# Two-layer conditioned transformer with attention, long convolution, retention and MLPs

A Trainium2 kernel in Tile, and a series of changes to it. Each change is traced through the code, then its result is given.

The kernel keeps the residual stream `self.res` in SBUF and runs an even layer and an odd layer, each followed by an MLP, and then a final norm. At the start of the even layer, `start_loads` brings the conditioning weights and the first projection weights in through the `raw`, `c2`, `pt`, `x0`, `hr` and `hi` tags, while `start` forms the norm, the modulation of each `kt`, the Hyena filter layers and the first projections. Projections split each operand into high and low F32R parts and add three products in PSUM, where the tags `m`, `a`, `d` and `n` have 3, 3, 1 and 1 slots. In `start`, `tc.manual_schedule` keeps PE, Activation, DVE and SP in code order. Tile's recorded reads and writes order the engines against each other and release each slot after the last access to its tile.

## The inputs

The reference program's inputs, by name, type and shape:

~~~text
x: float32 [1, 256, 1024]
c: float32 [1, 1024]
ctx: float32 [1, 256, 1024]
c_ctx: float32 [1024]
ada_w: float32 [2, 1024, 6144]
ada_b: float32 [2, 6144]
norm_mix_g: float32 [2, 1024]
norm_mlp_g: float32 [2, 1024]
mlp_w1: float32 [2, 1024, 4096]
mlp_w2: float32 [2, 4096, 1024]
ev_w_in: float32 [1, 1024, 2304]
ev_w_out: float32 [1, 1024, 1024]
hy_conv_w: float32 [1, 3, 1536]
hy_conv_b: float32 [1, 1536]
hy_w1: float32 [1, 33, 64]
hy_b1: float32 [1, 64]
hy_w2: float32 [1, 64, 64]
hy_b2: float32 [1, 64]
hy_w3: float32 [1, 64, 1024]
hy_freq: float32 [1, 64]
hy_decay: float32 [1, 2, 512]
hy_bias: float32 [1, 512]
attn_sink: float32 [1, 8]
od_w_in: float32 [1, 1024, 8192]
od_w_out: float32 [1, 2048, 1024]
ret_log_rate: float32 [1, 2, 4]
final_g: float32 [1024]
~~~

## The kernel

This version passes the check below. Parts that the changes do not touch are left out, as marked.

~~~python
import math
from contextlib import nullcontext
import numpy as np
import concourse.bass as bass
import concourse.tile as tile
from concourse import mybir
F32 = mybir.dt.float32
F32R = mybir.dt.float32r
BF16 = mybir.dt.bfloat16
AF = mybir.ActivationFunctionType
ALU = mybir.AluOpType
AX = mybir.AxisListType
P = 128
D = 1024
KT = 8
SEQ = 256
TOK = 512
D_FF = 4096
EPS = 1e-6
GRID_W = 64
HY = 512
NFREQ = 256
NEG = -1e30
TWO_PI = 2.0 * math.pi
MAGIC = 1.5 * 2.0**23
RET_HEADS = 4
MLP1_TAGS = ((("qh", "ql"), ("kh0", "kl0")), (("kh1", "kl1"), ("vh", "vl")))
PRIO = 400
NORM_PRIO = 700
START_PRIO = 2000
T2_MLP, T2_EVEN, T2_ODD = 8, 8, 6
EVEN_MORE = 1
ORDER = (0, 4, 1, 5, 2, 3)
SLOT0 = (2, 2, 2)
SLOTS = ((1, 1, 1, 1, 0, 2), (1, 1, 1, 1, 1, 1), (1, 1, 1, 1, 1, 1), (1, 1, 1, 2, 1, 1))
SPREAD2 = 2
SH_A, SC_A, G_A, SH_M, SC_M, G_M = range(6)
PAR = {}
# ... lines 39 to 46 left out
N_PAR = _n
CST = {}
# ... lines 49 to 52 left out
N_CST = _n
def unit_list():
    u = []
    def a(name, kts, c0):
        u.append((name, tuple(kts), tuple(range(c0, c0 + 128))))
    def b(name, cols, js=range(4)):
        for j in js:
            u.append((name, (2 * j, 2 * j + 1), tuple(cols)))
    def mlp(layer):
        def w1(g):
            if g == 0:
                b(f"w1_{layer}", range(512))
            for m in range(4 if g == 0 else 0, 8):
                a(f"w1_{layer}", range(8), g * 1024 + m * 128)
        def w2(g):
            for m in range(8):
                a(f"w2_{layer}", range(8 * g, 8 * g + 8), m * 128)
# ... lines 70 to 75 left out
    def qcols(t):
        return [*range(iq + 64 * t, iq + 64 * t + 64), *range(iq + 64 * (4 + t), iq + 64 * (4 + t) + 64)]
# ... lines 78 to 99 left out
def od_out_units(u, hd):
    for mp in range(4):
        u.append(("od_out", tuple(range(4 * hd, 4 * hd + 4)), tuple(range(256 * mp, 256 * mp + 256))))
class Build:
    def __init__(self, tc, I, out, dbg=None):
        self.tc, self.nc, self.I, self.out, self.dbg = tc, tc.nc, I, out, dbg
        nc = self.nc
        self.V, self.S, self.G, self.PE = nc.vector, nc.scalar, nc.gpsimd, nc.tensor
        self.queue, self.los = [], []
        self.engines = {mybir.EngineType.PE, mybir.EngineType.Activation, mybir.EngineType.DVE}
        self.n_units = len(unit_list())
        self.unit_made = 0
    def dump(self, name, ap):
        if self.dbg is not None and name in self.dbg:
            self.nc.sync.dma_start(self.dbg[name], ap)
    def mm(self, o, lhsT, rhs, start, stop):
        return self.PE.matmul(o, lhsT=lhsT, rhs=rhs, start=start, stop=stop)
    def mm3(self, o, lhs, rhs, first, last):
        (lh, ll), (rh, rl) = lhs, rhs
        self.mm(o, lh, rh, first, False)
        self.mm(o, lh, rl, False, False)
        self.last_mm = self.mm(o, ll, rh, False, last).ins
    def tt(self, o, a, b, op, eng=None):
        return (eng or self.V).tensor_tensor(o, a, b, op=op)
    def lo(self, o, x, hi, eng=None):
        return self.tt(o, x, hi.bitcast(F32), ALU.subtract, eng)
    def psm(self):
        return self.ps.tile([P, 512], F32, tag="m", name="psm", bufs=3)
    def psa(self):
        return self.ps.tile([P, 512], F32, tag="a", name="psa", bufs=3)
    def four(self):
        return [self.psm(), self.psm(), self.psm(), self.psa()]
    def psd(self):
        return self.ps.tile([P, 512], F32, tag="d", name="psd", bufs=1)
    def psn(self):
        return self.ps.tile([P, 512], F32, tag="n", name="psn", bufs=1)
    def t2(self, n=512):
        return self.tmp2.tile([P, n], F32, tag="t2", name="t2", bufs=self.n_t2)
    def nq(self):
        return self.tmp.tile([P, 512], F32, tag="nq", name="nq", bufs=4)
    def raw(self, src):
        t = self.wp.tile([P, 1024], F32, tag="raw", name="raw", bufs=5)
        self.last_dma = self.nc.sync.dma_start(t, src).ins
        return t
    def unit_raw(self):
        src = self.raw(self.I["w"][self.unit_made])
        self.unit_made += 1
        return src
    def make_unit(self, src=None):
        with self.tc.high_priority(PRIO):
            src = src or self.unit_raw()
            hi = self.wp.tile([P, 1024], F32R, tag="wh", name="wh", bufs=3)
            lo = self.wp.tile([P, 1024], F32R, tag="wl", name="wl", bufs=3)
            self.S.copy(hi, src)
            self.lo(lo, src, hi)
        return hi, lo
    def make_ahead(self):
        if self.unit_made < self.n_units:
            self.queue.append(self.make_unit())
    def unit(self, ahead=2):
        while len(self.queue) < ahead and self.unit_made < self.n_units:
            self.queue.append(self.make_unit())
        return self.queue.pop(0)
    def ada_mm(self, ps, kt, j, n, rhs):
        self.PE.matmul(
            ps[32 * j : 32 * j + 32, 0:n], lhsT=self.csil[:, kt, :], rhs=rhs,
            start=kt == 0, stop=kt == 7, tile_position=(0, 32 * j),
        )
    def ada_out(self, layer, ps, n, runs):
        sb = self.tmp.tile([P, n], F32, tag="ad", name="ad", bufs=1)
# ... lines 170 to 186 left out
    def first_mm(self, kt):
        ps = self.psd()
        for s in range(4):
            for j in range(4):
                c = 512 * (s % 2) + P * j
                self.PE.matmul(
                    ps[32 * j : 32 * j + 32, 0:P], lhsT=self.csil[:, s + 4 * (j // 2), :], rhs=self.first_in[kt][s // 2][c // 512][:, c % 512 : c % 512 + P],
                    start=s == 0, stop=s == 3, tile_position=(0, 32 * j),
                )
        return ps
    def first_copy(self, ps):
        sb = self.tmp.tile([P, P], F32, tag="ad", name="ad", bufs=1)
        self.S.copy(sb, ps[:, 0:P])
        return sb
    def first_turn(self, ps, sb):
        self.mm(ps[:, 0:4], sb, self.cst[:, CST["sel"][0] : CST["sel"][1]], True, True)
    def first_mod(self, ps, kt):
        m = self.mod[0][:, SH_A : SC_A + 1, kt]
        p0 = PAR["ada_b0"][0]
        bias = self.par[:, p0 : p0 + 16].rearrange("p (v k) -> p v k", v=2)[:, :, kt : kt + 1].to_broadcast([P, 2, 2])
        self.tt(m, ps[:, 0:4].rearrange("p (v i) -> p v i", v=2), bias, ALU.add)
        g0 = PAR["mix_g0"][0] + kt
        c = self.mod[0][:, SC_A, kt]
        self.V.tensor_scalar(c, c, 1.0, self.par[:, g0 : g0 + 1], op0=ALU.add, op1=ALU.mult)
# ... lines 211 to 222 left out
    def ada_rows(self, layer, vec, n):
        for kt in range(KT):
            src = self.raw(self.I["adat"][layer, vec, kt])
            for i in range(n):
                junk = self.tmp2.tile([P, 1024], F32, tag="ac", name="ac", bufs=2)
# ... lines 228 to 239 left out
    def more(self, n=1):
        for _ in range(n):
            while self.adas:
                try:
                    if next(self.adas[0]):
                        return
                    break
                except StopIteration:
                    self.adas.pop(0)
    def all_adas(self):
        while self.adas:
            self.more()
    def square(self, kt, g):
        sq = self.nq()
        self.S.activation(sq[:, g], self.res[:, kt, g], AF.Square)
        return sq
    def sums(self, T, n):
        acc = self.nq()
        g = slice(0, T)
        first = self.square(0, g)
        for kt in range(1, n):
            sq = self.square(kt, g)
            self.tt(acc[:, g], (first if kt == 1 else acc)[:, g], sq[:, g], ALU.add)
        return acc
    def rstd(self, acc, n, g, psr):
        rs = self.rstd_first(acc, n, g)
        self.across(rs, (g.stop - g.start) // P, psr[:, g], self.nq())
        return psr[:, g]
    def rstd_first(self, acc, n, g):
        return self.inv_sqrt(self.rstd_sums(self.rstd_parts(acc, n, g), g), (g.stop - g.start) // P, D)
    def rstd_parts(self, acc, n, g):
        for kt in range(n, KT - 1):
            sq = self.square(kt, g)
            self.tt(acc[:, g], acc[:, g], sq[:, g], ALU.add)
        return [acc] + ([self.square(KT - 1, g)] if n < KT else [])
    def rstd_sums(self, parts, g, ps=None):
        nt = (g.stop - g.start) // P
        ps = self.psa() if ps is None else ps
        for i, x in enumerate(parts):
            for t in range(nt):
                ts = slice(g.start + t * P, g.start + t * P + P)
                self.mm(ps[:, 2 * t : 2 * t + 2], x[:, ts], self.ones[:, 0:2], i == 0 and t == 0, i == len(parts) - 1 and t == nt - 1)
        return ps[:, 0 : 2 * nt].rearrange("p (t x) -> p t x", x=2)[:, :, 0]
    def across(self, rs, n, ps, dg):
        self.mm(ps, self.ones, self.diagonal(rs, n, dg), True, True)
    def diagonal(self, rs, n, dg):
        dg = dg[:, : n * P]
        self.tt(
            dg.rearrange("p (t j) -> p t j", t=n),
            self.ident.unsqueeze(1).to_broadcast([P, n, P]),
            rs.unsqueeze(2).to_broadcast([P, n, P]), ALU.mult,
        )
        return dg
    def inv_sqrt(self, x, n, count, eps=EPS):
        V = self.V
        r, a = (self.small.tile([P, 4], F32, tag=f"nw{i}", name="nw")[:, :n] for i in range(2))
        if eps:
            self.S.activation(r, x, AF.Abs_reciprocal_sqrt, bias=self.eps, scale=1.0 / count)
        else:
            self.S.activation(r, x, AF.Sqrt, bias=0.0, scale=1.0 / count)
            V.reciprocal(r, r)
        V.scalar_tensor_tensor(a, r, -0.5 / count, r, op0=ALU.mult, op1=ALU.mult)
        V.scalar_tensor_tensor(a, x, count * eps, a, op0=ALU.add, op1=ALU.mult)
        V.scalar_tensor_tensor(r, a, 1.5, r, op0=ALU.add, op1=ALU.mult)
        return r
    def modulated(self, layer, sh, sc, psr, h, kts, g, new):
        mod = self.mod[layer]
        parts = []
        for kt in kts:
            t = new()
            for i in range(2):
                s = slice(max(g.start, SEQ * i), min(g.stop, SEQ * i + SEQ))
                if s.start < s.stop:
                    parts.append((kt, t, s, mod[:, sc, kt, i : i + 1], mod[:, sh, kt, i : i + 1]))
        for kt, t, s, a, b in parts:
            r = psr[:, s.start - g.start : s.stop - g.start]
            self.V.scalar_tensor_tensor(t[:, s], self.res[:, kt, s], a, r, op0=ALU.mult, op1=ALU.mult)
            self.last_act = self.S.activation(h[kt][0][:, s], t[:, s], AF.Identity, bias=b).ins
            self.los.append((h[kt], t, s, b))
            self.lows(2)
    def lows(self, lag=0):
        while len(self.los) > lag:
            h, t, s, b = self.los.pop(0)
            self.last_lo = self.V.scalar_tensor_tensor(h[1][:, s], t[:, s], b, h[0][:, s].bitcast(F32), op0=ALU.add, op1=ALU.subtract).ins
    def norm_late(self, layer, sh, sc, h, part):
# ... lines 325 to 339 left out
        with self.tc.manual_schedule(engines={mybir.EngineType.PE}):
# ... lines 341 to 348 left out
            self.rms = self.tmp2.tile([P, SEQ + 2], F32, tag="diff", name="rms", bufs=1)
            with self.tc.high_priority(NORM_PRIO):
                self.S.copy(self.rms, ps[:, : SEQ + 2])
    def norm_proj(self, layer, sh, sc, h, part):
        lat, ctx = slice(0, SEQ), slice(SEQ, TOK)
        acc, both, late = self.begun
        prio = lambda: self.tc.high_priority(NORM_PRIO)
        def mod(g, *kts, flush=False):
            with prio():
                self.modulated(layer, sh, sc, both if g is lat else other, h, kts, g, self.nq if flush else self.t2)
                if flush:
                    self.lows()
# ... lines 361 to 392 left out
    def split(self, pool, tag, src, n):
        hi = pool.tile([P, n], F32R, tag=tag, name="hi")
        lo = pool.tile([P, n], F32R, tag=tag, name="lo")
        self.S.copy(hi, src)
        self.lo(lo, src, hi)
        return hi, lo
    def add_res(self, ps, layer, vec, m, g):
        for i in range(2):
            s = slice(max(g.start, SEQ * i), min(g.stop, SEQ * i + SEQ))
            if s.start < s.stop:
                r = self.res[:, m, s]
                self.V.scalar_tensor_tensor(r, ps[:, s], self.mod[layer][:, vec, m, i : i + 1], r, op0=ALU.mult, op1=ALU.add)
# ... lines 405 to 420 left out
    def proj_k(self, h, pss, kts, first, last, u=None, x0=0, ms=range(4)):
        wh, wl = u or self.unit()
        for x, kt in enumerate(kts):
            for m in ms:
                c = (x + x0) * 512 + m * 128
                self.mm3(pss[m], (wh[:, c : c + 128], wl[:, c : c + 128]), h[kt], first and x == 0, last and x == len(kts) - 1)
    def proj_a(self, h, T, ps=None, u=None, g=None, kts=range(8), first=0, last=7):
        ps = self.psm() if ps is None else ps
        wh, wl = u or self.unit()
        g = g or slice(0, T)
        for kt in kts:
            c = kt * 128
            self.mm3(ps[:, g], (wh[:, c : c + 128], wl[:, c : c + 128]), (h[kt][0][:, g], h[kt][1][:, g]), kt == first, kt == last)
        return ps
# ... lines 435 to 461 left out
    def mlp(self, layer, T, spread=0, pool=None):
        tc = self.tc
        with nullcontext(pool) if pool else tc.tile_pool(name="mlp", bufs=1, reuse_waits="tile") as pool:
            if layer == 0:
                self.tmp2, self.n_t2 = pool, T2_MLP
                self.cond = pool.tile([P, 2, 1024], F32, tag="cond", name="cond")
                self.nc.sync.dma_start(self.cond, self.I["ccrow"])
            TW = T if layer == 0 else T + 2
# ... lines 470 to 482 left out
            def evac(g, m, ps):
                if m == 0:
                    tags = [("hh", "hl")] * 2 if layer == 0 else MLP1_TAGS[g % 2]
                    hid[g] = [[pool.tile([P, 4 * T], F32R, tag=x, name="hid", bufs=1 if layer else 4) for x in pair] for pair in tags]
# ... lines 487 to 495 left out
                def rest():
                    if layer:
                        self.S.activation(q[:, :T], q[:, :T], AF.Relu, bias=q[:, T : T + 1])
                        self.S.activation(q[:, :T], q[:, :T], AF.Square)
                    self.S.copy(hh[:, sl], q[:, :T])
                    self.lo(hl[:, sl], q[:, :T], hh[:, sl])
# ... lines 502 to 532 left out
    def h_tiles(self, pool, T):
        h = []
        self.h_whole = []
        for i in range(2):
            hh = pool.tile([P, 4 * T], F32R, tag=f"hx{i}", name="hx")
            hl = pool.tile([P, 4 * T], F32R, tag=f"hy{i}", name="hy")
            self.h_whole.append((hh, hl))
            h += [(hh[:, j * T : j * T + T], hl[:, j * T : j * T + T]) for j in range(4)]
        return h
    def sine(self, o, ps, par):
        V = self.V
        fr, b = par
        a = self.nq()[:, :P]
        k = self.nq()[:, :P]
        V.tensor_scalar(a, ps, b, fr, op0=ALU.add, op1=ALU.mult)
        yield
        V.tensor_scalar(k, a, 1.0 / TWO_PI, MAGIC, op0=ALU.mult, op1=ALU.add)
        yield
        V.tensor_scalar(k, k, MAGIC, None, op0=ALU.subtract)
        yield
        c1 = 6.28125
        c2 = float(np.float32(np.round((TWO_PI - c1) * 2**21) / 2**21))
        c3 = float(np.float32(TWO_PI - c1 - c2))
        for c in (c1, c2, c3):
            V.scalar_tensor_tensor(a, k, -c, a, op0=ALU.mult, op1=ALU.add)
            yield
        lim = 3.1415925
        V.tensor_scalar(a, a, lim, -lim, op0=ALU.min, op1=ALU.max)
        self.S.activation(o, a, AF.Sin)
    def start_loads(self, pool):
        nc, I = self.nc, self.I
        self.hp = pool.tile([P, 256], F32, tag="c2", name="hyp")
        nc.scalar.dma_start(self.hp, I["hyp"])
        nc.scalar.dma_start(self.cst, I["cst"])
        self.first_in = {}
        self.first_w = []
        def ada0(kt, tiles):
            parts = []
            for i, t in enumerate(tiles):
                n = t.shape[-1]
                c, o = divmod(i * n, 1024)
                self.last_load = nc.sync.dma_start(t, I["ada0"][kt, c, :, o : o + n]).ins
                parts += [t[:, 512 * j : 512 * j + 512] for j in range(n // 512)]
            self.first_in[kt] = parts[:2], parts[2:]
        def raw(n):
            return [self.wp.tile([P, 1024], F32, tag="raw", name="raw", bufs=5) for _ in range(n)]
        def unit(halves=False):
            t = raw(1)[0]
            for x in range(2 if halves else 1):
                g = slice(512 * x, 512 * x + 512) if halves else slice(0, 1024)
                nc.sync.dma_start(t[:, g], I["w"][self.unit_made, :, g])
                if x == 0 and halves:
                    yield
            self.unit_made += 1
            self.first_w.append(t)
            yield
        whole = lambda *tags: [pool.tile([P, 1024], F32, tag=x, name="ada0") for x in tags]
        ada0(0, raw(2))
        u = unit(True)
        next(u)
        ada0(1, raw(2))
        next(u)
        ada0(2, whole("hr", "hi"))
        self.hid = pool.tile([P, 256], F32, tag="c2", name="hid")
        yield
        next(unit())
        x0 = pool.tile([P, 2, 1024], F32, tag="x0", name="ada0")
        ada0(3, [x0[:, 0], x0[:, 1]])
        self.row = pool.tile([P, 1536], F32, tag="pt", name="row")
        ada0(4, whole("pt", "pt"))
        next(unit())
        self.w3 = pool.tile([P, 1024], F32, tag="pt", name="w3")
        nc.sync.dma_start(self.row, I["hyrow"])
        nc.sync.dma_start(self.w3, I["w3"])
        for kt in (5, 6):
            ada0(kt, [pool.tile([P, 512], F32, tag="c2", name="ada0") for _ in range(4)])
        yield
        next(unit())
        ada0(7, raw(2))
        yield
    def start(self, pool, h, loads):
        tc, nc, V, S, G = self.tc, self.nc, self.V, self.S, self.G
        next(loads)
        hp = self.hp
        lat, ctx = slice(0, SEQ), slice(SEQ, TOK)
        everything = slice(0, TOK)
        engines = {mybir.EngineType.PE, mybir.EngineType.Activation, mybir.EngineType.DVE, mybir.EngineType.SP}
        b1, b2, fr = (self.par[:, PAR["hy"][0] + i : PAR["hy"][0] + i + 1] for i in range(3))
        t0 = CST["tneg"][0]
        dexp = pool.tile([P, 2, 2, 512], F32, tag="zt", name="dexp")
        ht = self.ht = pool.tile([P, 2, 2, 512], F32, tag="zt", name="ht")
        hid = self.hid
        half = [slice(64 * t, 64 * t + 64) for t in range(2)]
        ws = {}
        def steps(g, n=99):
            for _ in range(n):
                next(g, 0)
        with tc.manual_schedule(engines=engines):
            sq = {}
            def square(kt):
                sq[kt] = self.t2()
                S.activation(sq[kt], self.res[:, kt], AF.Square)
            def add(a, b):
                self.tt(sq[a], sq[a], sq.pop(b), ALU.add)
            def table(f):
                S.activation(self.small.tile([P, 4], F32, tag="pre", name="pre")[:, 0:1], self.eps, f)
            def weights_hi(kt):
                j, x = kt // 2, kt % 2
                if x == 0:
                    ws[j] = [self.wp.tile([P, 1024], F32R, tag=t, name=n, bufs=3) for t, n in (("wh", "hi"), ("wl", "lo"))]
                c = slice(512 * x, 512 * x + 512)
                S.copy(ws[j][0][:, c], self.first_w[j][:, c])
            def weights_lo(kt):
                j, x = kt // 2, kt % 2
                c = slice(512 * x, 512 * x + 512)
                self.lo(ws[j][1][:, c], self.first_w[j][:, c], ws[j][0][:, c])
            def layer(lhs, rhs):
                ps = self.psa()
                for t in range(2):
                    self.PE.matmul(ps[half[t], :P], lhsT=lhs[half[t]], rhs=rhs[half[t]], start=True, stop=True, tile_position=(64 * t, 64 * t))
                return ps
            table(AF.Silu)
            g0 = self.par[:, PAR["mix_g0"][0] : PAR["mix_g0"][1]]
            V.tensor_scalar(g0, g0, -0.5 / D, None, op0=ALU.mult)
            sums = self.psn()
            square(0)
            square(1)
            add(0, 1)
            square(2)
            square(3)
            c0 = PAR["cc"][0]
            S.activation(self.csil[:, :, 0:2], self.par[:, c0 : c0 + 16].rearrange("p (k i) -> p k i", i=2), AF.Silu)
            self.mm(sums, self.ones, sq[0], True, False)
            add(2, 3)
            square(4)
            square(5)
            pm = layer(hp[:, 0:64], hp[:, 64:192])
            self.mm(sums, self.ones, sq[2], False, False)
            add(4, 5)
            square(6)
            square(7)
            self.mm(sums, self.ones, sq[4], False, False)
            add(6, 7)
            self.mm(sums, self.ones, sq[6], False, True)
            table(AF.Abs_reciprocal_sqrt)
            sine = self.sine(hid[:, 0:P], pm[:, :P], (fr, b1))
            steps(sine, 6)
            ps = self.first_mm(0)
            next(loads)
            w3, row = self.w3, self.row
            psr, r0, q = self.t2(), self.t2(), self.t2()
            for g in (lat, ctx):
                S.activation(r0[:, g], sums[:, g], AF.Abs_reciprocal_sqrt, bias=self.eps, scale=1.0 / D)
                S.activation(q[:, g], r0[:, g], AF.Square)
                V.scalar_tensor_tensor(q[:, g], sums[:, g], D * EPS, q[:, g], op0=ALU.add, op1=ALU.mult)
                V.scalar_tensor_tensor(psr[:, g], q[:, g], -3.0 * D, r0[:, g], op0=ALU.add, op1=ALU.mult)
                if g is lat:
                    sb = self.first_copy(ps)
                    self.first_turn(ps, sb)
            self.first_mod(ps, 0)
            weights_hi(0)
            def begin(kt, g=None):
                self.modulated(0, SH_A, SC_A, psr, h, (kt,), everything, self.nq)
            begin(0)
            weights_lo(0)
            self.lows()
            ps = self.first_mm(1)
            sb = self.first_copy(ps)
            weights_hi(1)
            pss = self.four()
            table(AF.Sin)
            steps(sine)
            def product(kt, a, b):
                w, x = ws[kt // 2], h[kt]
                for m in range(4):
                    c = (kt % 2) * 512 + m * P
                    self.mm(pss[m], w[a][:, c : c + P], x[b], kt == 0 and a == 0 and b == 0, kt == 7 and b == 1)
            def hts(i):
                psh = [self.psa(), self.psa()]
                for t in range(2):
                    self.PE.matmul(psh[t], lhsT=hid[half[t], P : 2 * P], rhs=w3[half[t], 512 * i : 512 * i + 512], start=True, stop=True, tile_position=(64 * t, 0))
                for t in range(2):
                    self.tt(ht[:, t, i], psh[t], dexp[:, t, i], ALU.mult)
            acc = None
            for kt in range(8):
                if kt == 0:
                    product(kt, 0, 0)
                    self.first_turn(ps, sb)
                    self.first_mod(ps, 1)
                    weights_lo(1)
                    next(loads)
                if kt < 7:
                    begin(kt + 1)
                    self.lows()
                if kt:
                    product(kt, 0, 0)
                product(kt, 1, 0)
                if kt < 6:
                    ps = self.first_mm(kt + 2)
                    sb = self.first_copy(ps)
                    weights_hi(kt + 2)
                    weights_lo(kt + 2)
                if kt == 0:
                    pm = layer(hp[:, 192:256], hid[:, 0:P])
                if kt == 1:
                    steps(self.sine(hid[:, P : 2 * P], pm[:, :P], (fr, b2)))
                product(kt, 0, 1)
                if kt < 6:
                    self.first_turn(ps, sb)
                    self.first_mod(ps, kt + 2)
                if kt == 3:
                    table(AF.Exp)
                    S.activation(row[:, 0:1024], row[:, 0:1024], AF.Abs)
                if kt in (4, 5):
                    t = kt - 4
                    for i in range(2):
                        S.activation(dexp[:, t, i], row[:, 512 * i : 512 * i + 512], AF.Exp, scale=self.cst[:, t0 + t : t0 + t + 1])
                if kt in (5, 6):
                    i = kt - 5
# ... lines 752 to 754 left out
                    for t in range(2):
                        x = self.t2()
                        S.activation(x, ht[:, t, i], AF.Square)
                        if acc is None:
                            acc = x
                        else:
# ... lines 761 to 763 left out
    def filter_norm(self, pool):
        nc, V, S, G = self.nc, self.V, self.S, self.G
        ht = self.ht
        rs = self.inv_sqrt(self.rstd_sums([self.ht_sums], slice(0, 512), self.psd()), 4, 1, 0.0)
        yield 1
        rn = self.nq()
# ... lines 770 to 773 left out
        eo = pool.tile([P, 2, 2, 512], F32, tag="zt", name="eo")
# ... lines 775 to 777 left out
    def filter(self, pool):
# ... lines 779 to 782 left out
        self.hr = pool.tile([P, 2, 512], F32, tag="hr", name="hr")
        self.hi = pool.tile([P, 2, 512], F32, tag="hi", name="hi")
        self.hn = pool.tile([P, 512], F32, tag="hn", name="hn")
        def spec(o, tab, which, ft, real):
            ps = self.psm()
            for t in range(2):
                self.mm(ps, dft[:, tab, t, ft * 128 : ft * 128 + 128], eo[:, which, t], t == 0, t == 1)
            a = self.t2()
            self.tt(a, ps, rn, ALU.mult)
            if real:
                self.tt(a, a, bias, ALU.add)
            S.activation(o, a, AF.Copy, scale=self.cst[:, w0 + ft : w0 + ft + 1])
# ... lines 795 to 806 left out
    def conv(self, ps, idx, u=None):
        w0, b0 = PAR["conv_w"][0], PAR["conv_b"][0]
        w = [self.par[:, w0 + 12 * j + idx : w0 + 12 * j + idx + 1] for j in range(3)]
        u = self.t2() if u is None else u
        self.S.activation(u, ps, AF.Identity, scale=w[1], bias=self.par[:, b0 + idx : b0 + idx + 1])
        pv = ps.rearrange("p (g t) -> p g t", g=2)
        uv = u.rearrange("p (g t) -> p g t", g=2)
        self.V.scalar_tensor_tensor(uv[:, :, 1:], pv[:, :, :-1], w[0], uv[:, :, 1:], op0=ALU.mult, op1=ALU.add)
        self.V.scalar_tensor_tensor(uv[:, :, :-1], pv[:, :, 1:], w[2], uv[:, :, :-1], op0=ALU.mult, op1=ALU.add)
        return u
    def rope2d(self, ps, pool):
        return self.rope2d_of(self.rope2d_in(ps), pool)
    def rope2d_in(self, ps):
        x = self.t2()
        self.S.copy(x, ps)
        return x
    def rope2d_of(self, x, pool):
        sw = self.t2()
        lat = x[:, :SEQ]
        self.V.stream_shuffle(sw[:, :SEQ], lat, mask=[(i + 16) % 32 for i in range(32)])
        self.tt(sw[:, :SEQ], sw[:, :SEQ], self.rope[:, 1], ALU.mult)
        self.tt(lat, lat, self.rope[:, 0], ALU.mult)
        self.tt(lat, lat, sw[:, :SEQ], ALU.add)
        return self.split(pool, "c2", x, 512)
    def even(self):
        tc, nc, V, S, G, I = self.tc, self.nc, self.V, self.S, self.G, self.I
        with tc.tile_pool(name="even", bufs=1, reuse_waits="tile") as pool0:
            class Sized:
                bufs = {"c2": 10, "zt": 2, "x0": 1, "y": 4, "pt": 4}
                def tile(self, shape, dt, tag, name):
                    return pool0.tile(shape, dt, tag=tag, name=name, bufs=self.bufs.get(tag, 1))
            pool = Sized()
            self.tmp2, self.n_t2 = pool0, T2_EVEN
            self.rope = pool.tile([P, 2, SEQ], F32, tag="rope", name="rope")
            self.mask = pool.tile([P, 2, P], BF16, tag="mask", name="mask")
            self.identb = pool.tile([P, P], BF16, tag="identb", name="identb")
            hy = [pool.tile([P, 2048], F32R, tag="y", name="hy") for _ in range(4)]
            cols = lambda kt: slice((kt % 4) * 512, (kt % 4) * 512 + 512)
            h = [(hy[2 * (kt // 4)][:, cols(kt)], hy[2 * (kt // 4) + 1][:, cols(kt)]) for kt in range(8)]
            everything = slice(0, TOK)
            loads = self.start_loads(pool)
            pss = self.start(pool, h, loads)
            self.first_prio.close()
            with tc.issue_after(self.last_load):
                self.dft_raw = pool.tile([P, 2, 2, 256], F32, tag="x0", name="dftraw")
                nc.sync.dma_start(self.dft_raw, I["dft"])
                nc.sync.dma_start(self.rope, I["rope2"])
                mask_f = self.t2(256)
                nc.sync.dma_start(mask_f, I["mask2"])
            V.tensor_copy(self.mask, mask_f.rearrange("p (a b) -> p a b", a=2))
            V.tensor_copy(self.identb, self.ident)
            pk, pv, pq0, pq1 = pss
            q = [None] * 4
            self.qs = q
            zt, x1, x0, cat = [], {}, None, [None] * 8
            Y, tabs, pss = {}, [], []
            table = lambda n: [x[:, P * n : P * n + P] for x in tabs]
            vz = pool.tile([P, 4, P], F32, tag="v", name="v")
            later = []
            def turn(i, z):
                if not zt:
                    zt.extend(pool.tile([P, 4, 512], F32R, tag="zt", name="zt") for _ in range(2))
                pz = self.psm()
                for t in range(4):
                    self.PE.transpose(pz[:, t * P : t * P + P], z[:, t * P : t * P + P], self.ident)
                pz3 = pz.rearrange("p (t c) -> p t c", t=4)
                cs = slice(P * i, P * i + P)
                S.copy(zt[0][:, :, cs], pz3)
                self.lo(zt[1][:, :, cs], pz3, zt[0][:, :, cs])
            def item(n):
                nonlocal x0
                ps, u = self.psm(), self.unit()
                self.proj_a(h, TOK, ps, u, kts=range(4))
                yield
                self.proj_a(h, TOK, ps, u, kts=range(4, 8))
                before, later[:] = later[:], []
# ... lines 883 to 894 left out
                else:
                    if x0 is None:
                        x0 = pool.tile([P, 4, 512], F32, tag="x0", name="x0")
# ... lines 898 to 903 left out
            with tc.manual_schedule(engines={mybir.EngineType.PE}):
# ... lines 905 to 923 left out
                def halves():
                    for n in range(2, 14):
                        yield from item(n)
                        if n == 2:
                            yield from self.filter(pool)
                def spectrum(g, ft):
                    if ft == 0:
                        Y[g] = [pool.tile([P, 2, 2, 512], F32R, tag="y", name="y") for _ in range(2)]
# ... lines 932 to 947 left out
                def spectra():
                    raw = self.raw(I["dft2"])
                    tabs.extend(pool.tile([P, 1024], F32R, tag="pt", name="dft") for _ in range(2))
# ... lines 951 to 955 left out
                    for x in ORDER:
                        if x < 4:
                            spectrum(x // 2, x % 2)
                        else:
                            u = u or self.unit()
                            self.proj_k(cat, pss, (x,), x == 4, False, u, x - 4)
                        yield
                def fills():
                    yield from halves()
                    yield from spectra()
                fill = fills()
                def slot(n=1):
                    for _ in range(n):
                        next(fill, 0)
                for x in range(3):
                    heads[0][0][x]()
# ... lines 972 to 981 left out
                    heads[n][2]()
                for _ in range(99):
                    slot()
            S.activation(self.small.tile([P, 4], F32, tag="pre", name="pre"), self.last_sm, AF.Abs_reciprocal_sqrt)
            y = {}
            def back(g):
                ab = [self.psa(), self.psa()]
                for x, ps in enumerate(ab):
                    for ft in range(2):
                        ri = (x + ft) % 2
                        self.mm3(ps, table(4 + 2 * ft + ri), (Y[g][0][:, ft, ri], Y[g][1][:, ft, ri]), ft == 0, ft == 1)
                y[g], b = [self.t2(), self.t2()], self.t2()
                S.copy(b, ab[1])
                for o, op in zip(y[g], (ALU.add, ALU.subtract)):
                    self.tt(o, ab[0], b, op)
            back(0)
            self.proj_k(cat, pss, (6, 7), False, False)
            back(1)
            ch = pool.tile([P, 4, 512], F32R, tag="zt", name="ch")
            cl = pool.tile([P, 4, 512], F32R, tag="zt", name="cl")
            for ct in range(4):
                ps = self.psa()
                for g in range(2):
                    for x in range(2):
                        o = (2 * g + x) * P
                        self.PE.transpose(ps[:, o : o + P], y[g][x][:, ct * P : ct * P + P], self.ident)
                u = self.t2()
                ps4 = ps.rearrange("p (g x t) -> p g x t", g=2, x=2)
# ... lines 1010 to 1025 left out
    def attention(self, pool, t, k, vz, cat):
        V, S = self.V, self.S
        half = [slice(64 * u, 64 * u + 64) for u in range(2)]
        e = [[], []]
        st = [[self.small.tile([P, 4], F32, tag=f"at{i}", name="at", bufs=4) for i in range(4)] for _ in range(2)]
# ... lines 1031 to 1073 left out
        def turn(x):
            if not turned:
                turned.extend(pool.tile([P, 6, SEQ], F32, tag="pt", name="pt") for _ in range(2))
# ... lines 1077 to 1102 left out
    def odd(self, stop=False):
        tc, nc, V, S, G, I = self.tc, self.nc, self.V, self.S, self.G, self.I
        with tc.tile_pool(name="odd", bufs=1, reuse_waits="tile") as pool:
            self.tmp2, self.n_t2 = pool, T2_ODD
            h = self.h_tiles(pool, TOK)
            rope = pool.tile([P, 6, SEQ], F32, tag="rope", name="rope1")
            nc.sync.dma_start(rope, I["rope1"])
            diff = pool.tile([P, 2, 512], F32, tag="diff", name="diff")
            nc.sync.dma_start(diff, I["diff"])
            tri = pool.tile([P, 2, P], F32, tag="tri", name="tri")
            nc.sync.dma_start(tri, I["tri"])
            lg = pool.tile([P, 8], F32, tag="lg", name="lg")
# ... lines 1115 to 1131 left out
            def heads_qk(hd):
# ... lines 1133 to 1140 left out
                qh = pool.tile([P, 2, 2, SEQ], F32R, tag="qh", name="qh")
                ql = pool.tile([P, 2, 2, SEQ], F32R, tag="ql", name="ql")
                k = [
                    (pool.tile([P, 2, TOK], F32R, tag=f"kh{d}", name="kh"), pool.tile([P, 2, TOK], F32R, tag=f"kl{d}", name="kl"))
# ... lines 1145 to 1147 left out
                def put(hi, lo, x):
                    S.copy(hi, x)
                    self.lo(lo, x, hi)
# ... lines 1151 to 1163 left out
            def values():
# ... lines 1165 to 1173 left out
                vh = pool.tile([P, 4, 512], F32R, tag="vh", name="vh")
                vl = pool.tile([P, 4, 512], F32R, tag="vl", name="vl")
# ... lines 1176 to 1179 left out
            def scores(hd, q, k):
                out = []
                for d in range(2):
                    E = self.t2()
# ... lines 1184 to 1191 left out
                    sh = pool.tile([P, 896], F32R, tag=f"sh{d}", name="sh")
                    sl = pool.tile([P, 896], F32R, tag=f"sl{d}", name="sl")
# ... lines 1194 to 1208 left out
            def gates():
                sg = pool.tile([P, 2, 2, 512], F32, tag="sg", name="sg")
# ... lines 1211 to 1227 left out
            def outs(s, v, sg):
                for t in range(2):
                    ss = self.small.tile([P, 4], F32, tag="ss", name="ss")[:, :2]
# ... lines 1231 to 1243 left out
            def yt(sg):
                yh = pool.tile([P, 4, SEQ], F32R, tag="yh", name="yth", bufs=2)
                yl = pool.tile([P, 4, SEQ], F32R, tag="yl", name="ytl", bufs=2)
# ... lines 1247 to 1305 left out
    def run(self, stop=None):
        tc, nc, V, S, G, I = self.tc, self.nc, self.V, self.S, self.G, self.I
        from contextlib import ExitStack
        with ExitStack() as es:
            self.keep = es.enter_context(tc.tile_pool(name="keep", bufs=1))
            self.small = es.enter_context(tc.tile_pool(name="small", bufs=2))
            self.tmp = es.enter_context(tc.tile_pool(name="tmp", bufs=1))
            self.wp = es.enter_context(tc.tile_pool(name="wp", bufs=3))
            self.ps = es.enter_context(tc.tile_pool(name="ps", bufs=4, space=bass.MemoryType.PSUM))
# ... lines 1315 to 1317 left out
            self.par = keep.tile([P, N_PAR], F32, tag="par", name="par")
            self.cst = keep.tile([P, N_CST], F32, tag="cst", name="cst")
            self.res = keep.tile([P, KT, TOK], F32, tag="res", name="res")
            for k0, k1 in ((0, 2), (2, 4), (4, 6), (6, 7), (7, 8)):
                nc.sync.dma_start(self.res[:, k0:k1], I["x"][:, k0:k1])
            nc.scalar.dma_start(self.par, I["par"])
            self.ident = self.cst[:, CST["ident"][0] : CST["ident"][1]]
            self.ones = keep.tile([P, P], F32, tag="ones", name="ones")
            V.memset(self.ones, 1.0)
            self.eps = keep.tile([P, 1], F32, tag="eps", name="eps")
            V.memset(self.eps, EPS)
            self.csil = keep.tile([P, KT, 32], F32, tag="csil", name="csil")
            V.memset(self.csil, 0.0)
            self.nsink = keep.tile([P, 8], F32, tag="nsink", name="nsink")
            s0 = PAR["sink"][0]
            V.tensor_scalar(self.nsink, self.par[:, s0 : s0 + 8], -1.0, None, op0=ALU.mult)
            self.mod = [keep.tile([P, 6, KT, 2], F32, tag=f"mod{i}", name="mod") for i in range(2)]
            G.memset(self.mod[1], 0.0)
            self.even()
# ... lines 1337 to 1346 left out
    def final(self, hs):
        lat = slice(0, SEQ)
        f0 = PAR["fin_g"][0]
        banks = [[self.psa(), self.psa()], [self.psa(), self.psn()]]
        scaled = {}
        sums = self.psd()
        def product(m):
            ps = self.proj_a(hs, SEQ)
            with self.tc.high_priority(NORM_PRIO):
                self.add_res(ps, 1, G_M, m, lat)
        def scale(m):
            with self.tc.high_priority(NORM_PRIO):
                scaled[m] = self.t2(SEQ)
                g = self.par[:, f0 + m : f0 + m + 1]
                if m < 7:
                    self.S.activation(scaled[m], self.res[:, m, lat], AF.Copy, scale=g)
                else:
                    self.V.tensor_scalar(scaled[m], self.res[:, m, lat], g, None, op0=ALU.mult)
        def turn(m):
            for t in range(2):
                c = (m % 4) * P
                self.PE.transpose(banks[t][m // 4][:, c : c + P], scaled[m][:, t * P : t * P + P], self.ident)
# ... lines 1369 to 1386 left out
        with self.tc.high_priority(NORM_PRIO):
            rs = self.inv_sqrt(sums, 2, D)
            for t in range(2):
                y = self.wp.tile([P, 1024], F32, tag="raw", name="y", bufs=5)
# ... lines 1391 to 1448 left out
def arrange(a):
    f = {}
    def feat(v):
        return np.asarray(v).reshape(-1, P).T
# ... lines 1453 to 1457 left out
    f["ccrow"] = np.tile(np.stack([a["c"][0], a["c_ctx"]])[None], (P, 1, 1))
# ... lines 1459 to 1461 left out
    def put(name, v):
        par[:, PAR[name][0] : PAR[name][1]] = v
# ... lines 1464 to 1471 left out
    put("sink", np.tile(a["attn_sink"], (P, 1)))
    put("rate", np.tile(a["ret_log_rate"][0].reshape(1, 8), (P, 1)))
    par[:, PAR["hy"][0] : PAR["hy"][1]] = np.tile(np.stack([a["hy_b1"][0], a["hy_b2"][0], a["hy_freq"][0]], 1), (2, 1))
# ... lines 1475 to 1481 left out
    f["w3"] = np.tile(a["hy_w3"][0], (2, 1))
    f["hyrow"] = np.tile(np.concatenate([a["hy_decay"][0].reshape(-1), a["hy_bias"][0].reshape(-1)])[None], (P, 1))
# ... lines 1484 to 1504 left out
def kernel(**inputs):
# ... lines 1506 to 1509 left out
    I = {
        n: nc.dram_tensor(f"in_{n}", v.shape, mybir.dt.from_np(v.dtype), kind="ExternalInput").ap()
        for n, v in arrays.items()
    }
    out = nc.dram_tensor("out", (2, P, D), F32, kind="ExternalOutput").ap()
# ... lines 1515 to 1519 left out
~~~

## The check

Each version is built for the chip and then run in the instruction-level simulator with its race detector on. The run must end, and the outputs must be finite and agree with the reference within bounds. A version can fail by a data race (a PSUM bank conflict among them), a semaphore race, a deadlock, NaN or inf, wrong values, a read of memory that it has not written, or a refusal by the build. The simulator fills memory that was never written with NaN and refuses most reads of bytes that still belong to an earlier tile. Tile gives a tile its slot at its first write; tiles of one tag take their slots in the order in which the code first writes them, while other ready work may be reordered; a deadlock over slots is found when the kernel is built.

## Change 1, to the kernel above

~~~diff
--- before.py
+++ after.py
@@ -562,8 +562,8 @@
     def start_loads(self, pool):
         nc, I = self.nc, self.I
         self.hp = pool.tile([P, 256], F32, tag="c2", name="hyp")
-        nc.scalar.dma_start(self.hp, I["hyp"])
-        nc.scalar.dma_start(self.cst, I["cst"])
+        nc.sync.dma_start(self.hp, I["hyp"])
+        nc.sync.dma_start(self.cst, I["cst"])
         self.first_in = {}
         self.first_w = []
         def ada0(kt, tiles):
@@ -651,30 +651,37 @@
                 for t in range(2):
                     self.PE.matmul(ps[half[t], :P], lhsT=lhs[half[t]], rhs=rhs[half[t]], start=True, stop=True, tile_position=(64 * t, 64 * t))
                 return ps
+            idle = self.psa()
+            def fill(n):
+                for _ in range(n):
+                    self.mm(idle[:, 0:P], self.ones, self.ones, True, True)
             table(AF.Silu)
-            g0 = self.par[:, PAR["mix_g0"][0] : PAR["mix_g0"][1]]
-            V.tensor_scalar(g0, g0, -0.5 / D, None, op0=ALU.mult)
+            fill(12)
             sums = self.psn()
             square(0)
             square(1)
             add(0, 1)
             square(2)
             square(3)
-            c0 = PAR["cc"][0]
-            S.activation(self.csil[:, :, 0:2], self.par[:, c0 : c0 + 16].rearrange("p (k i) -> p k i", i=2), AF.Silu)
             self.mm(sums, self.ones, sq[0], True, False)
+            fill(3)
             add(2, 3)
             square(4)
             square(5)
+            self.mm(sums, self.ones, sq[2], False, False)
             pm = layer(hp[:, 0:64], hp[:, 64:192])
-            self.mm(sums, self.ones, sq[2], False, False)
+            fill(1)
             add(4, 5)
             square(6)
             square(7)
             self.mm(sums, self.ones, sq[4], False, False)
             add(6, 7)
             self.mm(sums, self.ones, sq[6], False, True)
+            c0 = PAR["cc"][0]
+            S.activation(self.csil[:, :, 0:2], self.par[:, c0 : c0 + 16].rearrange("p (k i) -> p k i", i=2), AF.Silu)
             table(AF.Abs_reciprocal_sqrt)
+            g0 = self.par[:, PAR["mix_g0"][0] : PAR["mix_g0"][1]]
+            V.tensor_scalar(g0, g0, -0.5 / D, None, op0=ALU.mult)
             sine = self.sine(hid[:, 0:P], pm[:, :P], (fr, b1))
             steps(sine, 6)
             ps = self.first_mm(0)
@@ -683,6 +690,10 @@
             psr, r0, q = self.t2(), self.t2(), self.t2()
             for g in (lat, ctx):
                 S.activation(r0[:, g], sums[:, g], AF.Abs_reciprocal_sqrt, bias=self.eps, scale=1.0 / D)
+                if g is ctx:
+                    sb = self.first_copy(ps)
+                    fill(2)
+                    self.first_turn(ps, sb)
                 S.activation(q[:, g], r0[:, g], AF.Square)
                 V.scalar_tensor_tensor(q[:, g], sums[:, g], D * EPS, q[:, g], op0=ALU.add, op1=ALU.mult)
                 V.scalar_tensor_tensor(psr[:, g], q[:, g], -3.0 * D, r0[:, g], op0=ALU.add, op1=ALU.mult)
@@ -697,6 +708,7 @@
             weights_lo(0)
             self.lows()
             ps = self.first_mm(1)
+            fill(5)
             sb = self.first_copy(ps)
             weights_hi(1)
             pss = self.four()
@@ -855,6 +867,8 @@
                 nc.sync.dma_start(mask_f, I["mask2"])
             V.tensor_copy(self.mask, mask_f.rearrange("p (a b) -> p a b", a=2))
             V.tensor_copy(self.identb, self.ident)
+            s0 = PAR["sink"][0]
+            V.tensor_scalar(self.nsink, self.par[:, s0 : s0 + 8], -1.0, None, op0=ALU.mult)
             pk, pv, pq0, pq1 = pss
             q = [None] * 4
             self.qs = q
@@ -1320,7 +1334,7 @@
             self.res = keep.tile([P, KT, TOK], F32, tag="res", name="res")
             for k0, k1 in ((0, 2), (2, 4), (4, 6), (6, 7), (7, 8)):
                 nc.sync.dma_start(self.res[:, k0:k1], I["x"][:, k0:k1])
-            nc.scalar.dma_start(self.par, I["par"])
+            nc.sync.dma_start(self.par, I["par"])
             self.ident = self.cst[:, CST["ident"][0] : CST["ident"][1]]
             self.ones = keep.tile([P, P], F32, tag="ones", name="ones")
             V.memset(self.ones, 1.0)
@@ -1329,8 +1343,6 @@
             self.csil = keep.tile([P, KT, 32], F32, tag="csil", name="csil")
             V.memset(self.csil, 0.0)
             self.nsink = keep.tile([P, 8], F32, tag="nsink", name="nsink")
-            s0 = PAR["sink"][0]
-            V.tensor_scalar(self.nsink, self.par[:, s0 : s0 + 8], -1.0, None, op0=ALU.mult)
             self.mod = [keep.tile([P, 6, KT, 2], F32, tag=f"mod{i}", name="mod") for i in range(2)]
             G.memset(self.mod[1], 0.0)
             self.even()
~~~

The change issues the `hyp`, `cst` and `par` loads from `nc.sync`, adds `fill` matmuls into an `idle` tile, places a `first_copy` and `first_turn` in the `ctx` pass, and computes `csil`, `g0` and `nsink` later. Two things are to be checked: whether each `first_copy` reads the sums of `first_mm(0)` intact in `ps`, and whether `idle` frees its `psa` slot before later tiles need it.

In `for g in (lat, ctx):` the `lat` pass still ends with `sb = self.first_copy(ps)` and `self.first_turn(ps, sb)`. That copy takes `ps[:, 0:P]` right after `first_mm(0)`, so its 128 columns are the sums. `first_turn` then writes `ps[:, 0:4]` with a start matmul, which overwrites: columns 0 to 3 now hold turned values, and columns 4 to 127 still hold sums.

The `ctx` pass runs the added `first_copy` on the same `ps`, behind that overwrite, so columns 0 to 3 of the second `sb` are no sums. A matmul computes `lhsT.T @ rhs`, so column p of `sb` feeds output partition p. The second turn is wrong in partitions 0 to 3, and `self.first_mod(ps, 0)` reads it after the loop.

`idle` holds one of three `psa` slots, beside `pm` and `pss[3]`. Its last write, `fill(5)`, stands before the second `layer` call needs a slot, so it is released in time. The first four features of `kt` 0 get a wrong shift and scale.

Verdict: it gives wrong values.

Result: the version gave wrong values.

~~~text
output 0 (1, 256, 1024): relative error 8.922e-02 (under 2e-2 is asked for); farthest at (0, 11, 460): 83.22245788574219 for 54.952754974365234
~~~

## Change 2, to the kernel above

~~~diff
--- before.py
+++ after.py
@@ -562,8 +562,8 @@
     def start_loads(self, pool):
         nc, I = self.nc, self.I
         self.hp = pool.tile([P, 256], F32, tag="c2", name="hyp")
-        nc.scalar.dma_start(self.hp, I["hyp"])
-        nc.scalar.dma_start(self.cst, I["cst"])
+        nc.sync.dma_start(self.hp, I["hyp"])
+        nc.sync.dma_start(self.cst, I["cst"])
         self.first_in = {}
         self.first_w = []
         def ada0(kt, tiles):
@@ -651,23 +651,26 @@
                 for t in range(2):
                     self.PE.matmul(ps[half[t], :P], lhsT=lhs[half[t]], rhs=rhs[half[t]], start=True, stop=True, tile_position=(64 * t, 64 * t))
                 return ps
+            idle = self.psa()
+            def fill(n):
+                for _ in range(n):
+                    self.mm(idle[:, 0:P], self.ones, self.ones, True, True)
             table(AF.Silu)
-            g0 = self.par[:, PAR["mix_g0"][0] : PAR["mix_g0"][1]]
-            V.tensor_scalar(g0, g0, -0.5 / D, None, op0=ALU.mult)
+            fill(12)
             sums = self.psn()
             square(0)
             square(1)
             add(0, 1)
             square(2)
             square(3)
-            c0 = PAR["cc"][0]
-            S.activation(self.csil[:, :, 0:2], self.par[:, c0 : c0 + 16].rearrange("p (k i) -> p k i", i=2), AF.Silu)
             self.mm(sums, self.ones, sq[0], True, False)
+            fill(3)
             add(2, 3)
             square(4)
             square(5)
+            self.mm(sums, self.ones, sq[2], False, False)
             pm = layer(hp[:, 0:64], hp[:, 64:192])
-            self.mm(sums, self.ones, sq[2], False, False)
+            fill(1)
             add(4, 5)
             square(6)
             square(7)
@@ -686,17 +689,16 @@
                 S.activation(q[:, g], r0[:, g], AF.Square)
                 V.scalar_tensor_tensor(q[:, g], sums[:, g], D * EPS, q[:, g], op0=ALU.add, op1=ALU.mult)
                 V.scalar_tensor_tensor(psr[:, g], q[:, g], -3.0 * D, r0[:, g], op0=ALU.add, op1=ALU.mult)
-                if g is lat:
-                    sb = self.first_copy(ps)
-                    self.first_turn(ps, sb)
             self.first_mod(ps, 0)
             weights_hi(0)
+            fill(4)
             def begin(kt, g=None):
                 self.modulated(0, SH_A, SC_A, psr, h, (kt,), everything, self.nq)
             begin(0)
             weights_lo(0)
             self.lows()
             ps = self.first_mm(1)
+            fill(5)
             sb = self.first_copy(ps)
             weights_hi(1)
             pss = self.four()
@@ -855,6 +857,8 @@
                 nc.sync.dma_start(mask_f, I["mask2"])
             V.tensor_copy(self.mask, mask_f.rearrange("p (a b) -> p a b", a=2))
             V.tensor_copy(self.identb, self.ident)
+            s0 = PAR["sink"][0]
+            V.tensor_scalar(self.nsink, self.par[:, s0 : s0 + 8], -1.0, None, op0=ALU.mult)
             pk, pv, pq0, pq1 = pss
             q = [None] * 4
             self.qs = q
@@ -1320,7 +1324,7 @@
             self.res = keep.tile([P, KT, TOK], F32, tag="res", name="res")
             for k0, k1 in ((0, 2), (2, 4), (4, 6), (6, 7), (7, 8)):
                 nc.sync.dma_start(self.res[:, k0:k1], I["x"][:, k0:k1])
-            nc.scalar.dma_start(self.par, I["par"])
+            nc.sync.dma_start(self.par, I["par"])
             self.ident = self.cst[:, CST["ident"][0] : CST["ident"][1]]
             self.ones = keep.tile([P, P], F32, tag="ones", name="ones")
             V.memset(self.ones, 1.0)
@@ -1329,8 +1333,6 @@
             self.csil = keep.tile([P, KT, 32], F32, tag="csil", name="csil")
             V.memset(self.csil, 0.0)
             self.nsink = keep.tile([P, 8], F32, tag="nsink", name="nsink")
-            s0 = PAR["sink"][0]
-            V.tensor_scalar(self.nsink, self.par[:, s0 : s0 + 8], -1.0, None, op0=ALU.mult)
             self.mod = [keep.tile([P, 6, KT, 2], F32, tag=f"mod{i}", name="mod") for i in range(2)]
             G.memset(self.mod[1], 0.0)
             self.even()
~~~

The change moves three loads to `nc.sync`, adds `fill` matmuls into an `idle` tile, moves `nsink`, and edits the `g0`, `csil`, `first_copy` and `first_turn` lines of `start`. Two things are to be checked: whether `self.csil` and the `mix_g0` columns hold their computed values when `first_mm` and `first_mod` read them, and whether `ps[:, 0:4]` holds turned sums when `first_mod(ps, 0)` reads it.

`V.memset(self.csil, 0.0)` in `run` zeroes all 32 columns of every `kt`. The `AF.Silu` line that filled `self.csil[:, :, 0:2]` is deleted, and the path from the memset through `even` and `start` to `ps = self.first_mm(0)` is printed without another write. `first_mm` passes `self.csil` as `lhsT`, so its 16 matmuls give zeros for each `kt`, and shift and scale keep only their bias.

The rescaling of `g0` is deleted too. `psr` is still `(q - 3.0 * D) * r0`; with `q` near `D` this is -2048 times the reciprocal root. The lost factor `-0.5 / D` is -1/2048, so `first_mod` multiplies by raw `mix_g0` and the scaled activations come out -2048 times too large.

No `first_turn` now stands between `first_mm(0)` and `self.first_mod(ps, 0)`, so `ps[:, 0:4]` holds features 0 to 3 by row group instead of one feature per partition. The zero `csil` is met first and makes those columns zero anyway. All values stay finite, but they are wrong.

Verdict: it gives wrong values.

Result: the version gave wrong values.

~~~text
output 0 (1, 256, 1024): relative error 1.415e+00 (under 2e-2 is asked for); farthest at (0, 151, 1002): 236.6013641357422 for -8.617448806762695
~~~

## Change 3, to the kernel above

~~~diff
--- before.py
+++ after.py
@@ -292,14 +292,12 @@
         return dg
     def inv_sqrt(self, x, n, count, eps=EPS):
         V = self.V
-        r, a = (self.small.tile([P, 4], F32, tag=f"nw{i}", name="nw")[:, :n] for i in range(2))
-        if eps:
-            self.S.activation(r, x, AF.Abs_reciprocal_sqrt, bias=self.eps, scale=1.0 / count)
-        else:
-            self.S.activation(r, x, AF.Sqrt, bias=0.0, scale=1.0 / count)
-            V.reciprocal(r, r)
-        V.scalar_tensor_tensor(a, r, -0.5 / count, r, op0=ALU.mult, op1=ALU.mult)
-        V.scalar_tensor_tensor(a, x, count * eps, a, op0=ALU.add, op1=ALU.mult)
+        v, r, a = (self.small.tile([P, 4], F32, tag=f"nw{i}", name="nw")[:, :n] for i in range(3))
+        self.S.activation(r, x, AF.Sqrt, bias=self.eps if eps else 0.0, scale=1.0 / count)
+        V.tensor_scalar(v, x, 1.0 / count, eps, op0=ALU.mult, op1=ALU.add)
+        V.reciprocal(r, r)
+        V.scalar_tensor_tensor(a, r, -0.5, r, op0=ALU.mult, op1=ALU.mult)
+        self.tt(a, a, v, ALU.mult)
         V.scalar_tensor_tensor(r, a, 1.5, r, op0=ALU.add, op1=ALU.mult)
         return r
     def modulated(self, layer, sh, sc, psr, h, kts, g, new):
@@ -647,50 +645,49 @@
                 c = slice(512 * x, 512 * x + 512)
                 self.lo(ws[j][1][:, c], self.first_w[j][:, c], ws[j][0][:, c])
             def layer(lhs, rhs):
-                ps = self.psa()
+                ps = self.psm()
                 for t in range(2):
                     self.PE.matmul(ps[half[t], :P], lhsT=lhs[half[t]], rhs=rhs[half[t]], start=True, stop=True, tile_position=(64 * t, 64 * t))
                 return ps
             table(AF.Silu)
-            g0 = self.par[:, PAR["mix_g0"][0] : PAR["mix_g0"][1]]
-            V.tensor_scalar(g0, g0, -0.5 / D, None, op0=ALU.mult)
-            sums = self.psn()
+            pm = layer(hp[:, 0:64], hp[:, 64:192])
+            sine = self.sine(hid[:, 0:P], pm[:, :P], (fr, b1))
+            steps(sine)
+            c0 = PAR["cc"][0]
+            S.activation(self.csil[:, :, 0:2], self.par[:, c0 : c0 + 16].rearrange("p (k i) -> p k i", i=2), AF.Silu)
             square(0)
+            pm = layer(hp[:, 192:256], hid[:, 0:P])
             square(1)
             add(0, 1)
+            sine = self.sine(hid[:, P : 2 * P], pm[:, :P], (fr, b2))
+            steps(sine, 6)
             square(2)
             square(3)
-            c0 = PAR["cc"][0]
-            S.activation(self.csil[:, :, 0:2], self.par[:, c0 : c0 + 16].rearrange("p (k i) -> p k i", i=2), AF.Silu)
-            self.mm(sums, self.ones, sq[0], True, False)
+            steps(sine)
             add(2, 3)
             square(4)
+            add(0, 2)
             square(5)
-            pm = layer(hp[:, 0:64], hp[:, 64:192])
-            self.mm(sums, self.ones, sq[2], False, False)
             add(4, 5)
             square(6)
+            add(0, 4)
             square(7)
-            self.mm(sums, self.ones, sq[4], False, False)
-            add(6, 7)
-            self.mm(sums, self.ones, sq[6], False, True)
-            table(AF.Abs_reciprocal_sqrt)
-            sine = self.sine(hid[:, 0:P], pm[:, :P], (fr, b1))
-            steps(sine, 6)
+            table(AF.Sqrt)
+            sums = self.rstd_sums([sq[6], sq[0], sq[7]], everything, self.psa())
             ps = self.first_mm(0)
             next(loads)
             w3, row = self.w3, self.row
-            psr, r0, q = self.t2(), self.t2(), self.t2()
-            for g in (lat, ctx):
-                S.activation(r0[:, g], sums[:, g], AF.Abs_reciprocal_sqrt, bias=self.eps, scale=1.0 / D)
-                S.activation(q[:, g], r0[:, g], AF.Square)
-                V.scalar_tensor_tensor(q[:, g], sums[:, g], D * EPS, q[:, g], op0=ALU.add, op1=ALU.mult)
-                V.scalar_tensor_tensor(psr[:, g], q[:, g], -3.0 * D, r0[:, g], op0=ALU.add, op1=ALU.mult)
-                if g is lat:
-                    sb = self.first_copy(ps)
+            rs = self.inv_sqrt(sums, 4, D)
+            sb = self.first_copy(ps)
+            weights_hi(0)
+            psr = self.psn()
+            dg = self.t2()
+            for t, g in enumerate((lat, ctx)):
+                self.diagonal(rs[:, 2 * t : 2 * t + 2], 2, dg[:, g])
+                if t == 0:
                     self.first_turn(ps, sb)
+                self.mm(psr[:, g], self.ones, dg[:, g], True, True)
             self.first_mod(ps, 0)
-            weights_hi(0)
             def begin(kt, g=None):
                 self.modulated(0, SH_A, SC_A, psr, h, (kt,), everything, self.nq)
             begin(0)
@@ -700,8 +697,6 @@
             sb = self.first_copy(ps)
             weights_hi(1)
             pss = self.four()
-            table(AF.Sin)
-            steps(sine)
             def product(kt, a, b):
                 w, x = ws[kt // 2], h[kt]
                 for m in range(4):
@@ -732,10 +727,6 @@
                     sb = self.first_copy(ps)
                     weights_hi(kt + 2)
                     weights_lo(kt + 2)
-                if kt == 0:
-                    pm = layer(hp[:, 192:256], hid[:, 0:P])
-                if kt == 1:
-                    steps(self.sine(hid[:, P : 2 * P], pm[:, :P], (fr, b2)))
                 product(kt, 0, 1)
                 if kt < 6:
                     self.first_turn(ps, sb)
~~~

The change rebuilds `inv_sqrt` on `AF.Sqrt` and `reciprocal`, computes both sine layers first in `start`, and forms `psr` in `psn` through `rstd_sums` and `diagonal`. Two things are to be checked: whether `psr` times the unscaled `mix_g0` gives the norm over all eight squares, and whether the `psm`, `psa` and `psn` slots are free when the manual order needs them.

The adds leave squares 0 to 5 in `sq[0]`, beside `sq[6]` and `sq[7]`, and `rstd_sums` receives these three parts. It issues 12 matmuls, and only the first has start set. The Trainium skill, PSUM — Partial Sum Buffer, says that start clears the bits of the whole bank, so each later column pair is first overwritten and then accumulated. `inv_sqrt` forms `r * (1.5 - 0.5 * v * r * r)` with `v = x / D + eps`, one Newton step. `diagonal` places `rs` on the diagonal and `self.ones` spreads it, so `psr[:, g]` is the plain reciprocal root on all partitions. No -2048 remains, so the unscaled `mix_g0` is right. The second start clears bits, and the `lat` data stays.

`psm` has 3 slots. The two `layer` tiles are read by the first step of each `sine`, ahead of the first `product`, so `four()` finds three. `psa` holds `sums` and then `pss[3]`, and each `hts` call takes the two slots beside `pss[3]`. `psn` holds only `psr`, since `sums` left it. Each release lies earlier in the manual order than the request.

Verdict: it passes the check.

Result: the version passed the check.

## Change 4, on top of change 3

~~~diff
--- before.py
+++ after.py
@@ -591,8 +591,6 @@
         ada0(1, raw(2))
         next(u)
         ada0(2, whole("hr", "hi"))
-        self.hid = pool.tile([P, 256], F32, tag="c2", name="hid")
-        yield
         next(unit())
         x0 = pool.tile([P, 2, 1024], F32, tag="x0", name="ada0")
         ada0(3, [x0[:, 0], x0[:, 1]])
@@ -602,24 +600,22 @@
         self.w3 = pool.tile([P, 1024], F32, tag="pt", name="w3")
         nc.sync.dma_start(self.row, I["hyrow"])
         nc.sync.dma_start(self.w3, I["w3"])
+        self.hid = pool.tile([P, 256], F32, tag="c2", name="hid")
         for kt in (5, 6):
             ada0(kt, [pool.tile([P, 512], F32, tag="c2", name="ada0") for _ in range(4)])
-        yield
-        next(unit())
+            if kt == 5:
+                next(unit())
         ada0(7, raw(2))
-        yield
-    def start(self, pool, h, loads):
+    def start(self, pool, h):
         tc, nc, V, S, G = self.tc, self.nc, self.V, self.S, self.G
-        next(loads)
-        hp = self.hp
+        hp, hid, w3, row = self.hp, self.hid, self.w3, self.row
         lat, ctx = slice(0, SEQ), slice(SEQ, TOK)
         everything = slice(0, TOK)
-        engines = {mybir.EngineType.PE, mybir.EngineType.Activation, mybir.EngineType.DVE, mybir.EngineType.SP}
+        engines = {mybir.EngineType.PE, mybir.EngineType.Activation, mybir.EngineType.DVE}
         b1, b2, fr = (self.par[:, PAR["hy"][0] + i : PAR["hy"][0] + i + 1] for i in range(3))
         t0 = CST["tneg"][0]
         dexp = pool.tile([P, 2, 2, 512], F32, tag="zt", name="dexp")
         ht = self.ht = pool.tile([P, 2, 2, 512], F32, tag="zt", name="ht")
-        hid = self.hid
         half = [slice(64 * t, 64 * t + 64) for t in range(2)]
         ws = {}
         def steps(g, n=99):
@@ -675,8 +671,6 @@
             table(AF.Sqrt)
             sums = self.rstd_sums([sq[6], sq[0], sq[7]], everything, self.psa())
             ps = self.first_mm(0)
-            next(loads)
-            w3, row = self.w3, self.row
             rs = self.inv_sqrt(sums, 4, D)
             sb = self.first_copy(ps)
             weights_hi(0)
@@ -695,7 +689,11 @@
             self.lows()
             ps = self.first_mm(1)
             sb = self.first_copy(ps)
+            self.first_turn(ps, sb)
+            self.first_mod(ps, 1)
             weights_hi(1)
+            weights_lo(1)
+            table(AF.Exp)
             pss = self.four()
             def product(kt, a, b):
                 w, x = ws[kt // 2], h[kt]
@@ -710,17 +708,10 @@
                     self.tt(ht[:, t, i], psh[t], dexp[:, t, i], ALU.mult)
             acc = None
             for kt in range(8):
-                if kt == 0:
-                    product(kt, 0, 0)
-                    self.first_turn(ps, sb)
-                    self.first_mod(ps, 1)
-                    weights_lo(1)
-                    next(loads)
                 if kt < 7:
                     begin(kt + 1)
                     self.lows()
-                if kt:
-                    product(kt, 0, 0)
+                product(kt, 0, 0)
                 product(kt, 1, 0)
                 if kt < 6:
                     ps = self.first_mm(kt + 2)
@@ -732,7 +723,6 @@
                     self.first_turn(ps, sb)
                     self.first_mod(ps, kt + 2)
                 if kt == 3:
-                    table(AF.Exp)
                     S.activation(row[:, 0:1024], row[:, 0:1024], AF.Abs)
                 if kt in (4, 5):
                     t = kt - 4
@@ -835,8 +825,8 @@
             cols = lambda kt: slice((kt % 4) * 512, (kt % 4) * 512 + 512)
             h = [(hy[2 * (kt // 4)][:, cols(kt)], hy[2 * (kt // 4) + 1][:, cols(kt)]) for kt in range(8)]
             everything = slice(0, TOK)
-            loads = self.start_loads(pool)
-            pss = self.start(pool, h, loads)
+            self.start_loads(pool)
+            pss = self.start(pool, h)
             self.first_prio.close()
             with tc.issue_after(self.last_load):
                 self.dft_raw = pool.tile([P, 2, 2, 256], F32, tag="x0", name="dftraw")
@@ -973,7 +963,7 @@
                     heads[n][2]()
                 for _ in range(99):
                     slot()
-            S.activation(self.small.tile([P, 4], F32, tag="pre", name="pre"), self.last_sm, AF.Abs_reciprocal_sqrt)
+            S.activation(self.small.tile([P, 4], F32, tag="pre", name="pre"), self.last_sm, AF.Sqrt)
             y = {}
             def back(g):
                 ab = [self.psa(), self.psa()]
~~~

The change makes `start_loads` a plain function that issues every load up front, drops SP from the manual schedule, and moves the `kt` 1 modulation, `table(AF.Exp)` and the first `product` in `start`. Two things are to be checked: whether each `raw` slot is released by earlier readers without a circular wait, and whether `hyp`, `hid` and the eight `ada0` tiles fit the `c2` slots together.

`start_loads` writes ten `raw` tiles over 5 slots: two for `ada0(0)`, one unit, two for `ada0(1)`, three more units, two for `ada0(7)`. The sixth and seventh reuse the `ada0(0)` slots, which `first_mm(0)` releases. The last three reuse the first unit's slot, released by `weights_lo(1)`, and the `ada0(1)` slots, released by `first_mm(1)`. Both stand before the `kt` loop, and neither needs a later `raw` tile.

`c2` has 10 slots, and `hyp`, the eight `ada0` tiles of `kt` 5 and 6, and `hid` are exactly 10, so none waits for a release. `hid` is first written by `AF.Sin` in `start`, after those eight loads in tag order. These loads stand behind the sixth `raw` load in the code, and that load waits for `first_mm(0)`, which follows the `layer` reading `hid` in PE order. The circle stays open because SP is outside the manual schedule: the `c2` loads are ready and may go ahead of the waiting load. Then `hid` is written, `first_mm(0)` runs, and its `raw` slots return.

Verdict: it passes the check.

Result: the version passed the check.
